# A change to a kernel

A Trainium2 kernel in Tile for eight cores. Each change is traced through the code before it is run; then its result is given, and at the end why.

## The inputs

From the reference program:

~~~python
D_MODEL = 1024
BATCH = 1
SEQ = 256
DEPTH = 2
EPS = 1e-6
D_FF = 4 * D_MODEL
CONV_CH = D_MODEL // 2
CONV_WIDTH = 31
ATTN_HEAD_DIM = 64
ATTN_HEADS = (D_MODEL // 2) // ATTN_HEAD_DIM
ATTN_WIDTH = ATTN_HEADS * ATTN_HEAD_DIM
MOBA_BLOCK = 256
MOBA_TOP_K = 3
MOBA_Q_CHUNK = 32
AB_IN_WIDTH = 2 * CONV_CH + 3 * ATTN_WIDTH
AB_OUT_WIDTH = CONV_CH + ATTN_WIDTH
LRU_WIDTH = D_MODEL
LRU_HEADS = 8
LRU_BLOCK = LRU_WIDTH // LRU_HEADS
LRU_CONV_WIDTH = 4
LRU_C = 8.0
N_EVEN = (DEPTH + 1) // 2
N_ODD = DEPTH // 2
kernel_name = "hybrid_conformer_moba_rglru_block"
_drawn_inputs = setup_float32
def setup_float32(seed: int = 0) -> dict:
    key = jax.random.key(0)
    ks = iter(jax.random.split(key, 32))
    f32 = jnp.float32
    def nrm(shape, fan_in):
        return jax.random.normal(next(ks), shape, f32) * (fan_in ** -0.5)
    def gain(shape):
        return 1.0 + 0.02 * jax.random.normal(next(ks), shape, f32)
    def bias(shape):
        return 0.01 * jax.random.normal(next(ks), shape, f32)
    x = jax.random.normal(next(ks), (BATCH, SEQ, D_MODEL), f32)
    a_c = jax.random.uniform(next(ks), (N_ODD, LRU_WIDTH), f32, 0.9, 0.999)
    a_base = a_c ** (1.0 / LRU_C)
    lam = jnp.log(a_base) - jnp.log1p(-a_base)
    return {
        "x": x,
        "mix_norm": gain((DEPTH, D_MODEL)),
        "mlp_norm": gain((DEPTH, D_MODEL)),
        "w_up": nrm((DEPTH, D_MODEL, D_FF), D_MODEL),
        "w_down": nrm((DEPTH, D_FF, D_MODEL), D_FF),
        "ab_w_in": nrm((N_EVEN, D_MODEL, AB_IN_WIDTH), D_MODEL),
        "ab_conv_w": nrm((N_EVEN, CONV_WIDTH, CONV_CH), CONV_WIDTH),
        "ab_ln_g": gain((N_EVEN, CONV_CH)),
        "ab_ln_b": bias((N_EVEN, CONV_CH)),
        "ab_w_out": nrm((N_EVEN, AB_OUT_WIDTH, D_MODEL), AB_OUT_WIDTH),
        "c_w_in": nrm((N_ODD, D_MODEL, 2 * LRU_WIDTH), D_MODEL),
        "c_conv_w": nrm((N_ODD, LRU_CONV_WIDTH, LRU_WIDTH), LRU_CONV_WIDTH),
        "c_conv_b": bias((N_ODD, LRU_WIDTH)),
        "c_w_r": nrm((N_ODD, LRU_HEADS, LRU_BLOCK, LRU_BLOCK), LRU_BLOCK),
        "c_b_r": bias((N_ODD, LRU_HEADS, LRU_BLOCK)),
        "c_w_i": nrm((N_ODD, LRU_HEADS, LRU_BLOCK, LRU_BLOCK), LRU_BLOCK),
        "c_b_i": bias((N_ODD, LRU_HEADS, LRU_BLOCK)),
        "c_lambda": lam,
        "c_w_out": nrm((N_ODD, LRU_WIDTH, D_MODEL), LRU_WIDTH),
        "final_norm": gain((D_MODEL,)),
    }
def setup_float32(seed=0):
    import zlib
    import numpy as np
    out = dict(_drawn_inputs(seed))
    spreads = {}
    factors = {'mix_norm': 2.85,
     'ab_ln_g': 14.1,
     'ab_ln_b': 27.884,
     'c_conv_b': 23.405,
     'c_b_r': 64.0,
     'c_b_i': 81.824,
     'final_norm': 23.476,
     'mlp_norm': 5.207}
    for name, (base, spread) in spreads.items():
        noise = np.random.default_rng([zlib.crc32(name.encode()), seed]).standard_normal(out[name].shape)
        drawn = base * np.exp(spread * noise) if base else spread * noise
        out[name] = __import__('jax').numpy.asarray(drawn.astype(out[name].dtype))
    for name, factor in factors.items():
        out[name] = (out[name] * factor).astype(out[name].dtype)
    return out
def setup_inputs():
    return {k: jnp.asarray(v).astype(jnp.bfloat16) for k, v in setup_float32(0).items()}
~~~

## The kernel

This version passes the check below.

~~~python
from concourse import mybir
import concourse.bass as bass
from concourse.masks import make_identity
AF = mybir.ActivationFunctionType
OP = mybir.AluOpType
AX = mybir.AxisListType
BF = mybir.dt.bfloat16
F32 = mybir.dt.float32
MESH = ("core_a", "core_b", "hbm")
GROUPS = [list(range(8))]
EPS = 1e-6
LOG_SET = "natural_log_exp_and_others"
def input_shard_spec():
    return {
        "w_up": (None, None, MESH),
        "w_down": (None, MESH, None),
        "ab_conv_w": (None, None, MESH),
        "ab_w_out": (None, None, "hbm"),
        "c_w_out": (None, None, "hbm"),
        "c_conv_w": (None, None, MESH),
        "c_conv_b": (None, MESH),
        "c_w_r": (None, MESH, None, None),
        "c_b_r": (None, MESH, None),
        "c_w_i": (None, MESH, None, None),
        "c_b_i": (None, MESH, None),
        "c_lambda": (None, MESH),
    }
def kernel(tc, ins, outs):
    with tc.sbuf_pool(name="sb", bufs=1) as sb, tc.psum_pool(name="ps", bufs=1) as psp:
        with tc.manual_schedule():
            body(tc, ins, outs, sb, psp)
def body(tc, ins, outs, sb, psp):
    nc = tc.nc
    V, S, P, T = nc.vector, nc.scalar, nc.gpsimd, nc.tensor
    out = outs[0]
    def st(shape, dt, name):
        return sb.tile(shape, dt, name=name)
    def bank(shape, dt, b, name):
        return psp.tile(shape, dt, name=name, tag="bank%d" % b)
    xs = st([128, 2, 1024], BF, "xs")
    nc.sync.dma_start(out=xs[:, 0, :], in_=ins["x"][0, 0:128, :])
    nc.scalar.dma_start(out=xs[:, 1, :], in_=ins["x"][0, 128:256, :])
    S.preload_act_table_set("exp_and_others")
    prA = st([16, 128], BF, "prA")
    nc.scalar.dma_start(out=prA[:], in_=ins["mix_norm"][:, :].rearrange("a (k p) -> (a k) p", p=128))
    prB = st([16, 128], BF, "prB")
    V.memset(prB[:], 0.0)
    prM = st([16, 128], BF, "prM")
    nc.scalar.dma_start(out=prB[0:15, :], in_=ins["ab_conv_w"][0, 0:30, :].rearrange("(j two) c -> j (two c)", two=2))
    nc.scalar.dma_start(out=prB[15:16, 0:64], in_=ins["ab_conv_w"][0, 30:31, :])
    pid = nc.sync.partition_id()
    half = pid % 2
    pidv = nc.vector.partition_id()
    halfv = pidv % 2
    win = st([128, 8, 5, 64], BF, "win")
    wsrc = ins["ab_w_in"][0].rearrange("(k p) (g c) -> p k g c", p=128, g=5)
    for g in (1, 0, 2, 3, 4):
        nc.sync.dma_start(out=win[:, :, g, :], in_=wsrc[:, :, g, bass.ds(pid * 64, 64)])
    nc.sync.dma_start(out=prM[:], in_=ins["mlp_norm"][:, :].rearrange("a (k p) -> (a k) p", p=128))
    lnp = st([128, 2, 4], BF, "lnp")
    nc.sync.dma_start(out=lnp[:, 0, :], in_=ins["ab_ln_g"][0].rearrange("(p b) -> p b", b=4))
    nc.sync.dma_start(out=lnp[:, 1, :], in_=ins["ab_ln_b"][0].rearrange("(p b) -> p b", b=4))
    xo = st([64, 512], BF, "xo")
    nc.sync.dma_start(out=xo[:], in_=ins["x"][0, bass.ds((pid // 2) * 64, 64), bass.ds(half * 512, 512)])
    wo0 = st([128, 8, 512], BF, "wo0")
    for h in (1, 0):
        for q in range(2):
            nc.sync.dma_start(
                out=wo0[:, 4 * h + 2 * q : 4 * h + 2 * q + 2, :],
                in_=ins["ab_w_out"][0, 512 * h : 512 * h + 512, :].rearrange("(p b) c -> p b c", b=4)[:, 2 * q : 2 * q + 2, :],
            )
    prC = st([8, 128], BF, "prC")
    nc.sync.dma_start(out=prC[0:4, :], in_=ins["c_conv_w"][0])
    for r, nm in ((4, "c_conv_b"), (7, "c_lambda")):
        nc.sync.dma_start(out=prC[r : r + 1, :], in_=ins[nm][:, :])
    for r, nm in ((5, "c_b_r"), (6, "c_b_i")):
        nc.sync.dma_start(out=prC[r : r + 1, :], in_=ins[nm][:, 0, :])
    wup = [st([128, 8, 512], BF, "wup%d" % i) for i in range(2)]
    wdn = [st([128, 4, 1024], BF, "wdn%d" % i) for i in range(2)]
    cwi = st([128, 8, 2, 128], BF, "cwi")
    wri = st([128, 2, 128], BF, "wri")
    wo1 = st([128, 8, 512], BF, "wo1")
    gf = st([128, 256], BF, "gf")
    gate_n = [0]
    def gate(t):
        P.memset(t, 0.0)
    def load_up(i, k0):
        nc.sync.dma_start(out=wup[i][:, k0 : k0 + 2, :], in_=ins["w_up"][i, 128 * k0 : 128 * k0 + 256, :].rearrange("(k p) c -> p k c", p=128))
    def load_dn(i, f):
        nc.sync.dma_start(out=wdn[i][:, f, :], in_=ins["w_down"][i, 128 * f : 128 * f + 128, :])
    def load_cwi():
        csrc = ins["c_w_in"][0].rearrange("(k p) (g c) -> p k g c", p=128, g=2)
        for g in (1, 0):
            for q in range(2):
                nc.sync.dma_start(out=cwi[:, 4 * q : 4 * q + 4, g, :], in_=csrc[:, 4 * q : 4 * q + 4, g, bass.ds(pid * 128, 128)])
        nc.sync.dma_start(out=wri[:, 0, :], in_=ins["c_w_r"][0, 0])
        nc.sync.dma_start(out=wri[:, 1, :], in_=ins["c_w_i"][0, 0])
    def load_wo1():
        for q in range(4):
            nc.sync.dma_start(out=wo1[:, 2 * q : 2 * q + 2, :], in_=ins["c_w_out"][0, 256 * q : 256 * q + 256, :].rearrange("(r p) c -> p r c", p=128))
    def load_gf():
        for q in range(4):
            nc.sync.dma_start(
                out=gf[32 * q : 32 * q + 32, :],
                in_=ins["final_norm"][256 * q : 256 * q + 256].partition_broadcast(32),
            )
    zc = st([64, 4, 2, 64], BF, "zc")
    ya = st([64, 4, 2, 64], BF, "ya")
    zcr = st([128, 4, 64], BF, "zcr")
    yar = st([128, 4, 64], BF, "yar")
    xg = [st([128, 4, 64], BF, "xg%d" % i) for i in range(2)]
    hx = [[st([128, 8, 64], BF, "hx%d_%d" % (i, p)) for p in range(4)] for i in range(2)]
    dn = [[st([128, 8, 2, 32], BF, "dn%d_%d" % (i, p)) for p in range(4)] for i in range(2)]
    dr = [[st([128, 8, 2, 32], BF, "dr%d_%d" % (i, p)) for p in range(4)] for i in range(2)]
    x2b = st([128, 8, 32], BF, "x2b")
    cx = st([128, 4, 8, 2, 32], BF, "cx")
    r2 = st([128, 32], F32, "r2")
    rb2 = st([128, 8, 32], F32, "rb2")
    yc = st([128, 4, 2, 64], BF, "yc")
    ycr = st([128, 8, 64], BF, "ycr")
    fo = st([128, 256], BF, "fo")
    fr = [st([32, 8, 256], BF, "fr%d" % q) for q in range(4)]
    shared = [zcr, yar, *hx[0], *hx[1], *dr[0], *dr[1], rb2, ycr, *fr, cx]
    with tc.collective(replica_groups=GROUPS, shared_outs=[t[:] for t in shared], sems=len(shared) + 3) as cc:
        sem_of = {id(t): s for t, s in zip(shared, cc.sems)}
        cx_sems = cc.sems[len(shared) - 1 :]
        def send(dst, src, pat, kind="rearrange", **kw):
            send_to(dst[:], sem_of[id(dst)], src, pat, kind, **kw)
        def send_to(dst, s, src, pat, kind="rearrange", **kw):
            inc = cc.remote_dma_broadcast_einops(dst, src, remote_sem=s, **{kind: pat}, **kw)
            cc.wait_inc(s, inc, acquire=[dst])
        idb = st([128, 128], BF, "idb")
        make_identity(nc, idb[:])
        onesb = st([128, 128], BF, "onesb")
        V.memset(onesb[:], 1.0)
        wrm = st([128, 512], BF, "wrm")
        V.memset(wrm[:], 0.0)
        nwarm = [0]
        def warm(n, cols=256):
            nwarm[0] += 1
            pwm = bank([128, 512], F32, 7, "pwm%d" % nwarm[0])
            for _ in range(n):
                T.matmul(pwm[:, 0:cols], onesb[:], wrm[:, 0:cols], start=True, stop=True)
        epst = st([128, 1], F32, "epst")
        V.memset(epst[:], EPS)
        nhalf = st([128, 2], F32, "nhalf")
        V.memset(nhalf[:], -0.5)
        quart = st([128, 1], F32, "quart")
        V.memset(quart[:], 0.25)
        stab = st([128, 8], F32, "stab")
        for h in range(8):
            V.memset(stab[:, h : h + 1], 2.0 ** -(h + 1))
        slope = st([128, 1], F32, "slope")
        V.tensor_copy(slope[:], stab[:, bass.ds(pidv, 1)])
        idf = st([128, 128], F32, "idf")
        V.tensor_copy(idf[:], idb[:])
        id2 = st([128, 64], F32, "id2")
        V.tensor_scalar(id2[0:64, :], idf[0:64, 0:64], 0.5, None, op0=OP.mult)
        V.tensor_scalar(id2[64:128, :], idf[64:128, 64:128], 0.5, None, op0=OP.mult)
        dist = st([128, 384], F32, "dist")
        P.iota(dist[:, 0:128], [[1, 128]], base=0, channel_multiplier=-1, allow_small_or_imprecise_dtypes=True)
        P.iota(dist[:, 128:384], [[1, 256]], base=-128, channel_multiplier=-1, allow_small_or_imprecise_dtypes=True)
        bias0 = st([128, 384], BF, "bias0")
        V.tensor_scalar(bias0[:], dist[:], slope[:], None, op0=OP.mult)
        bias = st([128, 384], BF, "bias")
        P.affine_select(bias[:, 0:128], bias0[:, 0:128], [[-1, 128]], OP.is_ge, -1e30, base=0, channel_multiplier=1)
        P.affine_select(bias[:, 128:384], bias0[:, 128:384], [[-1, 256]], OP.is_ge, -1e30, base=128, channel_multiplier=1)
        onesf = st([128, 128], F32, "onesf")
        P.memset(onesf[:], 1.0)
        onel = st([128, 128], BF, "onel")
        P.memset(onel[:], 1.0 / 512)
        z2 = st([128, 288], BF, "z2")
        P.memset(z2[:], 0.0)
        xp = st([128, 260], BF, "xp")
        P.memset(xp[:], 0.0)
        ssq = st([128, 3], F32, "ssq")
        junk0 = st([128, 1024], BF, "junk0")
        junk1 = st([128, 1024], BF, "junk1")
        S.activation(junk0[:], xs[:, 0, :], AF.Square, scale=1.0 / 32, accum_out=ssq[:, 0:1])
        S.activation(junk0[:, 0:512], xs[:, 1, 0:512], AF.Square, scale=1.0 / 32, accum_out=ssq[:, 1:2])
        V.scalar_tensor_tensor(
            junk1[:, 0:512], xs[:, 1, 512:1024], 1.0 / 1024, xs[:, 1, 512:1024], op0=OP.mult, op1=OP.mult, accum_out=ssq[:, 2:3]
        )
        rx = st([128, 2], F32, "rx")
        sse = st([128, 2], F32, "sse")
        P.tensor_tensor(sse[:, 0:1], ssq[:, 0:1], epst[:], op=OP.add)
        P.tensor_tensor(rx[:, 0:1], sse[:, 0:1], nhalf[:, 0:1], op=OP.pow)
        V.scalar_tensor_tensor(sse[:, 1:2], ssq[:, 1:2], EPS, ssq[:, 2:3], op0=OP.add, op1=OP.add)
        P.tensor_tensor(rx[:, 1:2], sse[:, 1:2], nhalf[:, 0:1], op=OP.pow)
        pxb = [bank([128, 3, 256], BF, b, "px%d" % b) for b in (0, 1, 5)]
        def px(k):
            return pxb[k // 3][:, k % 3, :]
        warm(5)
        prAT = st([128, 16], F32, "prAT")
        ppa = bank([128, 16], BF, 2, "ppa")
        prBT = st([128, 16], F32, "prBT")
        ppb = bank([128, 16], BF, 4, "ppb")
        for i in range(2):
            for k in range(8):
                T.transpose(px(k)[:, 128 * i : 128 * i + 128], xs[:, i, 128 * k : 128 * k + 128], idb[:])
            if i == 0:
                T.transpose(ppa[:], prA[:], idb[0:16, 0:16])
        T.transpose(ppb[:], prB[:], idb[0:16, 0:16])
        V.tensor_copy(prAT[:], ppa[:])
        V.tensor_copy(prBT[:], ppb[:])
        warm(4)
        def gmix(a, k):
            return prAT[:, 8 * a + k : 8 * a + k + 1]
        xt = st([128, 8, 256], BF, "xt")
        dg = st([128, 2, 128], F32, "dg")
        dve_k = (0, 1, 2, 6, 7)
        for k in range(8):
            if k in dve_k:
                V.tensor_scalar(xt[:, k, :], px(k), gmix(0, k), None, op0=OP.mult)
            else:
                S.activation(xt[:, k, :], px(k), AF.Copy, scale=gmix(0, k))
            if k in (1, 2):
                V.tensor_scalar(dg[:, k - 1, :], idf[:], rx[:, k - 1 : k], None, op0=OP.mult)
        dd = st([128, 16, 64], BF, "dd")
        P.tensor_tensor(
            dd[:],
            id2[:].unsqueeze(1).broadcast_to([128, 16, 64]),
            prBT[:].unsqueeze(2).broadcast_to([128, 16, 64]),
            op=OP.mult,
        )
        def gmlp(a, k):
            return prMT[:, 8 * a + k : 8 * a + k + 1]
        prMT = st([128, 16], F32, "prMT")
        def scale_w(w, k, g, eng):
            if eng is S:
                S.activation(w, w, AF.Copy, scale=g)
            else:
                eng.tensor_scalar(w, w, g, None, op0=OP.mult)
        def scale_up(i, k, eng):
            scale_w(wup[i][:, k, :], k, gmlp(i, k), eng)
        korder = (0, 3, 1, 4, 2, 5, 6, 7)
        pvg = bank([128, 256], F32, 3, "pvg")
        for n, k in enumerate(korder):
            T.matmul(pvg[:], win[:, k, 0:2, :], xt[:, k, :], start=(n == 0), stop=(n == 7))
        prb = bank([128, 256], F32, 6, "prb")
        for i in range(2):
            T.matmul(prb[:, 128 * i : 128 * i + 128], onesf[:], dg[:, i, :], start=True, stop=True)
        rbx = st([128, 256], F32, "rbx")
        S.copy(rbx[:], prb[:])
        pqk = bank([128, 256], F32, 4, "pqk")
        for k in range(8):
            T.matmul(pqk[:], win[:, k, 2:4, :], xt[:, k, :], start=(k == 0), stop=(k == 7))
        psc = bank([128, 384], F32, 5, "psc")
        gt = st([64, 256], F32, "gt")
        V.tensor_tensor(gt[:], pvg[64:128, :], rbx[64:128, :], op=OP.mult)
        S.activation(gt[:], gt[:], AF.Tanh, scale=0.5)
        vt = st([64, 256], F32, "vt")
        V.tensor_tensor(vt[:], pvg[0:64, :], rbx[0:64, :], op=OP.mult)
        qT = st([64, 256], BF, "qT")
        kT = st([64, 256], BF, "kT")
        for h in range(2):
            hs_ = slice(128 * h, 128 * h + 128)
            V.scalar_tensor_tensor(z2[0:64, 30 + 128 * h : 158 + 128 * h], gt[:, hs_], 1.0, vt[:, hs_], op0=OP.add, op1=OP.mult)
            V.scalar_tensor_tensor(z2[64:128, 29 + 128 * h : 157 + 128 * h], gt[:, hs_], 1.0, vt[:, hs_], op0=OP.add, op1=OP.mult)
        V.scalar_tensor_tensor(qT[:], pqk[0:64, :], 0.125, rbx[0:64, :], op0=OP.mult, op1=OP.mult)
        V.tensor_tensor(kT[:], pqk[64:128, :], rbx[64:128, :], op=OP.mult)
        T.matmul(psc[:, 0:128], idb[:], bias[:, 0:128], start=True, stop=False, skip_group_check=True)
        T.matmul(psc[:, 128:384], idb[:], bias[:, 128:384], start=False, stop=False, skip_group_check=True)
        pv = bank([128, 2, 64], F32, 2, "pv")
        for i in range(2):
            for k in range(8):
                T.matmul(pv[:, i, :], xt[:, k, 128 * i : 128 * i + 128], win[:, k, 4, :], start=(k == 0), stop=(k == 7))
        vb = st([128, 2, 64], BF, "vb")
        for i in range(2):
            S.activation(vb[:, i, :], pv[:, i, :], AF.Copy, scale=rx[:, i : i + 1])
        S.preload_act_table_set(LOG_SET)
        pxo = bank([128, 4, 64], BF, 1, "pxo")
        for k in range(4):
            T.transpose(pxo[:, k, :], xo[:, 128 * k : 128 * k + 128], idb[0:64, 0:64])
        ppm = bank([128, 16], BF, 3, "ppm")
        T.transpose(ppm[:], prM[:], idb[0:16, 0:16])
        xres = st([128, 4, 64], F32, "xres")
        S.copy(xres[:], pxo[:])
        S.copy(prMT[:], ppm[:])
        lnf = st([128, 2, 4], F32, "lnf")
        S.copy(lnf[:], lnp[:])
        pcv = [bank([64, 128], F32, b, "pcv%d" % b) for b in (6, 0)]
        def dup_half(dst, src, h, eng):
            d = dst[:, 2 * h : 2 * h + 2, :, :]
            a = src[:].rearrange("p (s t) -> p s t", s=2).unsqueeze(2).broadcast_to([64, 2, 2, 64])
            if eng is S:
                S.copy(d, a)
            else:
                V.tensor_copy(d, a)
        for h in range(2):
            for j in range(16):
                T.matmul(pcv[h][:], dd[:, j, :], z2[:, 128 * h + 2 * j : 128 * h + 2 * j + 128], start=(j == 0), stop=(j == 15))
            dup_half(zc, pcv[h], h, (V, S)[h])
        T.matmul(psc[:, 128:384], qT[:, 128:256], kT[:], start=False, stop=True, skip_group_check=True)
        T.matmul(psc[:, 0:128], qT[:, 0:128], kT[:, 0:128], start=False, stop=True, skip_group_check=True)
        send(zcr, zc[:].rearrange("p s d t -> p (s d) t"), "R (a b) S t -> S (R a) b t", sizes={"b": 4})
        gate(wup[0][0:1, 0, 0:1])
        for k0 in (0, 4, 2, 6):
            load_up(0, k0)
        nmx = st([128, 2], F32, "nmx")
        sm = st([128, 2], F32, "sm")
        rs = st([128, 2], F32, "rs")
        pe = st([128, 384], BF, "pe")
        sl = (slice(0, 128), slice(128, 384))
        for i in (1, 0):
            V.tensor_reduce(nmx[:, i : i + 1], psc[:, sl[i]], axis=AX.X, op=OP.max, negate=True)
            S.activation(pe[:, sl[i]], psc[:, sl[i]], AF.Exp, bias=nmx[:, i : i + 1], accum_out=sm[:, i : i + 1])
        warm(6)
        zsq = st([128, 4, 64], BF, "zsq")
        V.tensor_tensor(zsq[:], zcr[:], zcr[:], op=OP.mult)
        pst = bank([128, 2, 64], F32, 2, "pst")
        pst2 = bank([128, 64], F32, 6, "pst2")
        for b in range(4):
            T.matmul(pst[:, 0, :], onel[:], zcr[:, b, :], start=(b == 0), stop=(b == 3))
        for b in range(4):
            T.matmul(pst2[:], onel[:], zsq[:, b, :], start=(b == 0), stop=(b == 3))
        mu = st([128, 64], F32, "mu")
        var = st([128, 64], F32, "var")
        ppt = bank([128, 3, 128], BF, 1, "ppt")
        pt = st([128, 3, 128], BF, "pt")
        zd = st([128, 4, 64], F32, "zd")
        rstd = st([128, 64], F32, "rstd")
        def bc_b(ap):
            return ap.unsqueeze(1).broadcast_to([128, 4, 64])
        def probs(i):
            V.tensor_scalar(pe[:, sl[i]], pe[:, sl[i]], rs[:, i : i + 1], None, op0=OP.mult)
            for j in ((1, 2), (0,))[1 - i]:
                T.transpose(ppt[:, j, :], pe[:, 128 * j : 128 * j + 128], idb[:])
        V.tensor_copy(mu[:], pst[:, 0, :])
        P.tensor_tensor(zd[:], zcr[:], bc_b(mu[:]), op=OP.subtract)
        P.tensor_tensor(zd[:], zd[:], lnf[:, 0, :].unsqueeze(2).broadcast_to([128, 4, 64]), op=OP.mult)
        V.reciprocal(rs[:, 1:2], sm[:, 1:2])
        V.tensor_tensor(var[:], mu[:], mu[:], op=OP.mult)
        probs(1)
        V.tensor_tensor(var[:], pst2[:], var[:], op=OP.subtract)
        V.reciprocal(rs[:, 0:1], sm[:, 0:1])
        V.tensor_scalar(var[:], var[:], 0.0, None, op0=OP.max)
        probs(0)
        S.activation(rstd[:], var[:], AF.Ln, bias=epst[:])
        S.activation(rstd[:], rstd[:], AF.Exp, scale=-0.5)
        S.preload_act_table_set("silu_and_others")
        V.tensor_copy(pt[:], ppt[:])
        warm(4)
        po = [bank([64, 128], F32, b, "po%d" % b) for b in (3, 4)]
        T.matmul(po[1][:], vb[:, 0, :], pt[:, 1, :], start=True, stop=False)
        T.matmul(po[1][:], vb[:, 1, :], pt[:, 2, :], start=False, stop=True)
        T.matmul(po[0][:], vb[:, 0, :], pt[:, 0, :], start=True, stop=True)
        dup_half(ya, po[1], 1, S)
        dup_half(ya, po[0], 0, S)
        send(yar, ya[:].rearrange("p s d t -> p (s d) t"), "R (a b) S t -> S (R a) b t", sizes={"b": 4})
        gate(wdn[0][0:1, 0, 0:1])
        for f in (0, 1):
            load_dn(0, f)
        V.tensor_tensor(zd[:], zd[:], bc_b(rstd[:]), op=OP.mult)
        V.tensor_tensor(zd[:], zd[:], lnf[:, 1, :].unsqueeze(2).broadcast_to([128, 4, 64]), op=OP.add)
        ycv = st([128, 4, 64], BF, "ycv")
        S.activation(ycv[:], zd[:], AF.Silu)
        for k in (0, 4):
            scale_up(0, k, V)
        warm(6)
        def out_proj(i, w, rhs_of, groups, res, before=None):
            pw = [bank([128, 64], F32, (0, 5, 2, 4)[m], "pw%d_%d" % (i, m)) for m in range(4)]
            for gi, grp in enumerate(groups):
                if gi and before:
                    before()
                for m in range(4):
                    for n, kt in enumerate(grp):
                        T.matmul(
                            pw[m][:], w[:, kt, 128 * m : 128 * m + 128], rhs_of(kt),
                            start=(gi == 0 and n == 0), stop=(gi == len(groups) - 1 and n == len(grp) - 1),
                        )
                    if gi == len(groups) - 1:
                        V.tensor_tensor(xg[i][:, m, :], pw[m][:], res[:, m, :], op=OP.add)
                        send(hx[i][m], xg[i][:, m, :], "R p t -> S p R t", "repeat")
        def own_x1(i):
            x1 = st([128, 2, 4, 32], F32, "x1_%d" % i)
            for m in range(4):
                V.tensor_copy(x1[:, :, m, :], hx[i][m][:, bass.ds((pidv // 2) * 2, 2), bass.ds(halfv * 32, 32)])
            return x1[:].rearrange("p a m t -> p (a m) t")
        def up(i):
            pz = [bank([128, 256], F32, (1, 3, 4, 6)[f], "pz%d_%d" % (i, f)) for f in range(4)]
            hid = [st([128, 256], BF, "hid%d_%d" % (i, f)) for f in range(4)]
            ks = [(0, 0), (4, 1), (1, 0), (5, 1), (2, 0), (6, 1), (3, 0), (7, 1)]
            def mm(f, n):
                k, c = ks[n]
                T.matmul(
                    pz[f][:],
                    wup[i][:, k, 128 * f : 128 * f + 128],
                    hx[i][k % 4][:, c::2, :],
                    start=(n == 0),
                    stop=(n == 7),
                )
            for n in range(4):
                for f in range(4):
                    mm(f, n)
            x1 = own_x1(i)
            sq = st([128, 8, 32], BF, "sq1_%d" % i)
            P.tensor_tensor(sq[:], x1, x1, op=OP.mult)
            for f in range(4):
                for n in range(4, 8):
                    mm(f, n)
                rl = st([128, 256], F32, "rl%d_%d" % (i, f))
                S.activation(rl[:], pz[f][:], AF.Relu)
                V.scalar_tensor_tensor(hid[f][:], pz[f][:], 0.0, rl[:], op0=OP.max, op1=OP.mult)
            return hid, x1, sq
        def down(i, hid, x1, sq, extra):
            pd = {}
            def mm(m, f):
                if f == 0:
                    pd[m] = bank([128, 256], F32, (0, 5, 7, 1, 3, 4, 6, 0)[m], "pd%d_%d" % (i, m))
                T.matmul(pd[m][:], wdn[i][:, f, 128 * m : 128 * m + 128], hid[f][:], start=(f == 0), stop=(f == 3))
            def evac(m):
                src = pd[m][:].rearrange("p (s t) -> p s t", s=8)
                dst = dn[i][m // 2][:, :, m % 2, :]
                if m % 2 == 0:
                    S.copy(dst, src)
                else:
                    V.tensor_copy(dst, src)
                    send(dr[i][m // 2], dn[i][m // 2][:], "R p S m t -> S p R m t")
            for f in range(4):
                for m in range(4):
                    mm(m, f)
            vv = st([128, 32], F32, "vv%d" % i)
            rq = st([128, 32], F32, "rq%d" % i)
            xm = st([128, 8, 32], F32, "xm%d" % i)
            pm = bank([128, 32], F32, 2, "pm%d" % i)
            for k in range(8):
                T.matmul(pm[:], onesb[:], sq[:, k, :], start=(k == 0), stop=(k == 7))
            for m in range(4):
                evac(m)
            V.tensor_scalar(vv[:], pm[:], 1.0 / 1024, EPS, op0=OP.mult, op1=OP.add)
            V.tensor_tensor(xm[:], x1, bc_m(vv[:], 8), op=OP.mult)
            for m in range(4, 8):
                for f in range(4):
                    mm(m, f)
                evac(m)
                if m == 5:
                    V.reciprocal(rq[:], vv[:])
                if m < 7:
                    extra(m)
            return rq, xm
        def reduce_piece(i, p, xm):
            psu = bank([128, 2, 32], F32, (2, 5, 1, 3)[p], "psu%d_%d" % (i, p))
            if p == 3:
                T.matmul(psu[:], idf[:], xm[:, 2 * p : 2 * p + 2, :], start=True, stop=False)
            for r in range(8):
                T.matmul(psu[:], idb[:], dr[i][p][:, r, :, :], start=(p < 3 and r == 0), stop=(p == 3 and r == 7))
            if p < 3:
                T.matmul(psu[:], idf[:], xm[:, 2 * p : 2 * p + 2, :], start=False, stop=True)
            return psu
        def bc_m(ap, n):
            return ap.unsqueeze(1).broadcast_to([128, n, 32])
        def rhs0(kt):
            return ycv[:, kt, :] if kt < 4 else yar[:, kt - 4, :]
        out_proj(0, wo0, rhs0, ((4, 5, 6, 7), (0, 1, 2, 3)), xres, lambda: warm(6))
        gate(wdn[0][0:1, 2, 0:1])
        for f in (2, 3):
            load_dn(0, f)
        load_cwi()
        for k in (1, 5, 2, 6, 3, 7):
            scale_up(0, k, S if k in (5, 3) else V)
        S.preload_act_table_set(LOG_SET)
        prCT = st([128, 8], F32, "prCT")
        ppc = bank([128, 8], BF, 1, "ppc")
        T.transpose(ppc[:], prC[:], idb[0:8, 0:8])
        V.tensor_copy(prCT[:], ppc[:])
        warm(8)
        hid, x1, sq = up(0)
        lam = prCT[:, 7:8]
        ch = st([128, 4], F32, "ch")
        bh = st([128, 2], F32, "bh")
        dc = st([128, 4, 128], BF, "dc")
        V.tensor_scalar(ch[:, 0:1], lam, -1.0, 0.0, op0=OP.mult, op1=OP.max)
        V.scalar_tensor_tensor(ch[:, 1:2], lam, -1.0, lam, op0=OP.mult, op1=OP.min)
        V.tensor_scalar(bh[:], prCT[:, 5:7], 0.5, None, op0=OP.mult)
        S.activation(ch[:, 2:3], ch[:, 1:2], AF.Exp)
        S.activation(ch[:, 2:3], ch[:, 2:3], AF.Ln, bias=1.0)
        def extra0(m):
            ks = ((0, 1, 2), (3, 4, 5), (6, 7))[m - 4]
            for k in ks:
                scale_w(cwi[:, k, :, :], k, gmix(1, k), S if k in (1, 4) else V)
        rq, xm = down(0, hid, x1, sq, extra0)
        V.tensor_tensor(ch[:, 2:3], ch[:, 2:3], ch[:, 0:1], op=OP.add)
        V.tensor_scalar(ch[:, 3:4], ch[:, 2:3], -4.0, None, op0=OP.mult)
        P.tensor_tensor(
            dc[:],
            idf[:].unsqueeze(1).broadcast_to([128, 4, 128]),
            prCT[:, 0:4].unsqueeze(2).broadcast_to([128, 4, 128]),
            op=OP.mult,
        )
        sq2 = st([128, 8, 32], BF, "sq2")
        pxr = bank([128, 256], F32, 4, "pxr")
        pg = bank([128, 256], F32, 6, "pg")
        pm2 = bank([128, 32], F32, 0, "pm2")
        def cmm(p):
            for g, ps in ((1, pxr), (0, pg)):
                for k in (2 * p, 2 * p + 1):
                    T.matmul(ps[:], cwi[:, k, g, :], cx[:, p, :, k % 2, :], start=(k == 0), stop=(k == 7))
        def smm(p):
            for k in (2 * p, 2 * p + 1):
                T.matmul(pm2[:], onesb[:], sq2[:, k, :], start=(k == 0), stop=(k == 7))
        for p in range(4):
            psu = reduce_piece(0, p, xm)
            if p >= 2:
                smm(p - 2)
            if p < 3:
                warm(1)
            ms = slice(2 * p, 2 * p + 2)
            V.tensor_tensor(x2b[:, ms, :], psu[:], bc_m(rq[:], 2), op=OP.mult)
            send_to(cx[:, p], cx_sems[p], x2b[:, ms, :], "R p m t -> S p R m t", "repeat")
            S.activation(sq2[:, ms, :], x2b[:, ms, :], AF.Square, scale=1.0 / 32)
        smm(2)
        cmm(0)
        smm(3)
        S.activation(r2[:], pm2[:], AF.Ln, bias=epst[:])
        S.activation(r2[:], r2[:], AF.Exp, scale=-0.5)
        S.preload_act_table_set("exp_and_others")
        send(rb2, r2[:], "R p t -> S p R t", "repeat")
        gate(wo1[0:1, 0, 0:1])
        load_wo1()
        for k0 in (0, 4, 2, 6):
            load_up(1, k0)
        load_gf()
        cmm(1)
        cmm(2)
        cmm(3)
        warm(3)
        rbf = rb2[:].rearrange("p r t -> p (r t)")
        gh = st([128, 256], F32, "gh")
        xc = st([128, 256], BF, "xc")
        gs = st([128, 256], F32, "gs")
        sg = st([128, 2, 256], F32, "sg")
        aa = st([128, 256], F32, "aa")
        a2 = st([128, 256], F32, "a2")
        mt = st([128, 256], F32, "mt")
        ix = st([128, 256], F32, "ix")
        gg = st([128, 256], BF, "gg")
        hs = [st([128, 128], (F32, BF)[h], "hs%d" % h) for h in range(2)]
        pc4 = [bank([128, 128], F32, b, "pc4_%d" % b) for b in (2, 0)]
        pri = [bank([128, 2, 128], F32, b, "pri%d" % b) for b in (5, 1)]
        C0 = 2.0 * 0.7978845608028654
        C1 = C0 * 4 * 0.044715
        H = (slice(0, 128), slice(128, 256))
        for h in range(2):
            V.tensor_tensor(xp[:, 3 + 128 * h : 131 + 128 * h], pxr[:, H[h]], rbf[:, H[h]], op=OP.mult)
            for j in range(4):
                T.matmul(pc4[h][:], dc[:, j, :], xp[:, j + 128 * h : j + 128 * h + 128], start=(j == 0), stop=(j == 3))
        V.scalar_tensor_tensor(gh[:], pg[:], 0.5, rbf, op0=OP.mult, op1=OP.mult)
        P.tensor_tensor(gs[:], gh[:], gh[:], op=OP.mult)
        for h in range(2):
            V.tensor_scalar(xc[:, H[h]], pc4[h][:], prCT[:, 4:5], None, op0=OP.add)
            for j in range(2):
                T.matmul(pri[h][:, j, :], wri[:, j, :], xc[:, H[h]], start=True, stop=True)
        warm(24)
        for h in range(2):
            S.activation(sg[:, 0, H[h]], pri[h][:, 0, :], AF.Tanh, scale=0.5, bias=bh[:, 0:1])
            S.activation(sg[:, 1, H[h]], pri[h][:, 1, :], AF.Tanh, scale=0.5, bias=bh[:, 1:2])
            S.activation(aa[:, H[h]], sg[:, 0, H[h]], AF.Exp, scale=ch[:, 3:4], bias=ch[:, 3:4])
            if h == 0:
                V.scalar_tensor_tensor(gs[:], gs[:], C0 / C1, gh[:], op0=OP.add, op1=OP.mult)
            V.scalar_tensor_tensor(ix[:, H[h]], sg[:, 1, H[h]], 1.0, xc[:, H[h]], op0=OP.add, op1=OP.mult)
            V.tensor_tensor(a2[:, H[h]], aa[:, H[h]], aa[:, H[h]], op=OP.mult)
            if h == 0:
                S.activation(gs[:], gs[:], AF.Tanh, scale=C1)
        S.preload_act_table_set("sqrt_and_others")
        V.scalar_tensor_tensor(gg[:], gs[:], 1.0, gh[:], op0=OP.add, op1=OP.mult)
        for h in range(2):
            S.activation(mt[:, H[h]], a2[:, H[h]], AF.Sqrt, scale=-0.25, bias=quart[:])
        dup = lambda t: t.rearrange("p (s t) -> p s t", s=2).unsqueeze(2).broadcast_to([128, 2, 2, 64])
        for h in range(2):
            V.tensor_tensor(ix[:, H[h]], ix[:, H[h]], mt[:, H[h]], op=OP.mult)
        for h in range(2):
            V.tensor_tensor_scan(
                hs[h][:], aa[:, H[h]], ix[:, H[h]], 0.0 if h == 0 else hs[0][:, 127:128], op0=OP.mult, op1=OP.add
            )
        for h in range(2):
            V.tensor_tensor(yc[:, 2 * h : 2 * h + 2, :, :], dup(hs[h][:]), dup(gg[:, H[h]]), op=OP.mult)
        send(ycr, yc[:].rearrange("p s d t -> p (s d) t"), "R p S t -> S p R t")
        res1 = st([128, 4, 64], F32, "res1")
        for a in range(2):
            V.tensor_copy(
                res1[:, 2 * a : 2 * a + 2, :].rearrange("p m (r t) -> p m r t", r=2),
                cx[:, bass.ds(halfv * 2 + a, 1), bass.ds((pidv // 2) * 2, 2), :, :].rearrange("p o r m t -> p (o m) r t"),
            )
        for k in (0, 4, 2, 6):
            scale_up(1, k, V)
        for k in (1, 5, 3, 7):
            scale_up(1, k, S)
        warm(24)
        out_proj(1, wo1, lambda kt: ycr[:, kt, :], (range(8),), res1)
        gate(wdn[1][0:1, 0, 0:1])
        for f in range(4):
            load_dn(1, f)
        warm(8)
        hid, x3, sq3 = up(1)
        rq, xm = down(1, hid, x3, sq3, lambda m: None)
        pft = bank([128, 256], BF, 4, "pft")
        pms = bank([128, 1], F32, 6, "pms")
        sq4 = st([128, 8, 4, 32], BF, "sq4")
        x4 = st([128, 8, 32], BF, "x4")
        def fin_t(p):
            for mi in range(2):
                T.transpose(pft[32 * p : 32 * p + 32, 128 * mi : 128 * mi + 128], x4[:, 2 * p + mi, :], idb[:])
        def fin_s(p):
            for m in (2 * p, 2 * p + 1):
                T.matmul(pms[:], sq4[:, m, :, :], onesb[:, 0:1], start=(m == 0), stop=(m == 7))
        for p in range(4):
            psu = reduce_piece(1, p, xm)
            if p >= 2:
                fin_t(p - 2)
                fin_s(p - 2)
            ms = slice(2 * p, 2 * p + 2)
            V.tensor_tensor(x4[:, ms, :], psu[:], bc_m(rq[:], 2), op=OP.mult)
            S.activation(sq4[:, ms, :, :], x4[:, ms, :].unsqueeze(2).broadcast_to([128, 2, 4, 32]), AF.Square, scale=1.0 / 32)
        for p in (2, 3):
            fin_t(p)
            fin_s(p)
        rf = st([128, 1], F32, "rf")
        S.activation(rf[:], pms[:], AF.Sqrt, bias=epst[:])
        V.reciprocal(rf[:], rf[:])
        V.scalar_tensor_tensor(fo[:], pft[:], rf[:], gf[:], op0=OP.mult, op1=OP.mult)
        for q in range(4):
            send(fr[q], fo[32 * q : 32 * q + 32, :], "R p c -> S p R c", "repeat")
        for q in range(4):
            (nc.sync, nc.scalar)[q % 2].dma_start(
                out=out[0, :, 256 * q : 256 * q + 256].rearrange("(r t) c -> t r c", t=32),
                in_=fr[q][:],
            )
~~~

## The check

Each version is built for the chip and then run in the instruction-level simulator with its race detector on. The run must end, and the outputs must be finite and agree with the reference within bounds. A version can fail by a data race, a semaphore race, a deadlock, NaN or inf, wrong values, a read of memory that it has not written, or a refusal by the build. The simulator fills memory that was never written with NaN and refuses most reads of bytes that still belong to an earlier tile. Tile gives a tile its slot at its first write; tiles of one tag take their slots in the order in which the code first writes them, while other ready work may be reordered; a deadlock over slots is found when the kernel is built.

## Change 1, to the kernel above

~~~diff
--- before.py
+++ after.py
@@ -170,9 +170,8 @@
         onel = st([128, 128], BF, "onel")
         P.memset(onel[:], 1.0 / 512)
         z2 = st([128, 288], BF, "z2")
-        P.memset(z2[:], 0.0)
+        V.memset(z2[:], 0.0)
         xp = st([128, 260], BF, "xp")
-        P.memset(xp[:], 0.0)
         ssq = st([128, 3], F32, "ssq")
         junk0 = st([128, 1024], BF, "junk0")
         junk1 = st([128, 1024], BF, "junk1")
@@ -187,9 +186,9 @@
         P.tensor_tensor(rx[:, 0:1], sse[:, 0:1], nhalf[:, 0:1], op=OP.pow)
         V.scalar_tensor_tensor(sse[:, 1:2], ssq[:, 1:2], EPS, ssq[:, 2:3], op0=OP.add, op1=OP.add)
         P.tensor_tensor(rx[:, 1:2], sse[:, 1:2], nhalf[:, 0:1], op=OP.pow)
-        pxb = [bank([128, 3, 256], BF, b, "px%d" % b) for b in (0, 1, 5)]
+        pxb = [bank([128, 3, 256], BF, b, "px%d" % b) for b in (0, 1, 5, 3)]
         def px(k):
-            return pxb[k // 3][:, k % 3, :]
+            return pxb[3][:, 0, :] if k == 7 else pxb[k // 3][:, k % 3, :]
         warm(5)
         prAT = st([128, 16], F32, "prAT")
         ppa = bank([128, 16], BF, 2, "ppa")
@@ -202,20 +201,31 @@
                 T.transpose(ppa[:], prA[:], idb[0:16, 0:16])
         T.transpose(ppb[:], prB[:], idb[0:16, 0:16])
         V.tensor_copy(prAT[:], ppa[:])
-        V.tensor_copy(prBT[:], ppb[:])
-        warm(4)
+        warm(3)
         def gmix(a, k):
             return prAT[:, 8 * a + k : 8 * a + k + 1]
         xt = st([128, 8, 256], BF, "xt")
         dg = st([128, 2, 128], F32, "dg")
-        dve_k = (0, 1, 2, 6, 7)
-        for k in range(8):
-            if k in dve_k:
+        prb = bank([128, 256], F32, 6, "prb")
+        rbx = st([128, 256], F32, "rbx")
+        def xt_evac(k, eng):
+            if eng is S:
+                S.activation(xt[:, k, :], px(k), AF.Copy, scale=gmix(0, k))
+            else:
                 V.tensor_scalar(xt[:, k, :], px(k), gmix(0, k), None, op0=OP.mult)
-            else:
-                S.activation(xt[:, k, :], px(k), AF.Copy, scale=gmix(0, k))
-            if k in (1, 2):
-                V.tensor_scalar(dg[:, k - 1, :], idf[:], rx[:, k - 1 : k], None, op0=OP.mult)
+        for k in (3, 4, 5):
+            xt_evac(k, S)
+        xt_evac(0, V)
+        V.tensor_scalar(dg[:, 0, :], idf[:], rx[:, 0:1], None, op0=OP.mult)
+        V.tensor_copy(prBT[:], ppb[:])
+        xt_evac(1, V)
+        V.tensor_scalar(dg[:, 1, :], idf[:], rx[:, 1:2], None, op0=OP.mult)
+        xt_evac(2, V)
+        xt_evac(6, V)
+        for i in range(2):
+            T.matmul(prb[:, 128 * i : 128 * i + 128], onesf[:], dg[:, i, :], start=True, stop=True)
+        S.copy(rbx[:], prb[:])
+        xt_evac(7, S)
         dd = st([128, 16, 64], BF, "dd")
         P.tensor_tensor(
             dd[:],
@@ -234,14 +244,9 @@
         def scale_up(i, k, eng):
             scale_w(wup[i][:, k, :], k, gmlp(i, k), eng)
         korder = (0, 3, 1, 4, 2, 5, 6, 7)
-        pvg = bank([128, 256], F32, 3, "pvg")
+        pvg = bank([128, 256], F32, 2, "pvg")
         for n, k in enumerate(korder):
             T.matmul(pvg[:], win[:, k, 0:2, :], xt[:, k, :], start=(n == 0), stop=(n == 7))
-        prb = bank([128, 256], F32, 6, "prb")
-        for i in range(2):
-            T.matmul(prb[:, 128 * i : 128 * i + 128], onesf[:], dg[:, i, :], start=True, stop=True)
-        rbx = st([128, 256], F32, "rbx")
-        S.copy(rbx[:], prb[:])
         pqk = bank([128, 256], F32, 4, "pqk")
         for k in range(8):
             T.matmul(pqk[:], win[:, k, 2:4, :], xt[:, k, :], start=(k == 0), stop=(k == 7))
@@ -261,7 +266,7 @@
         V.tensor_tensor(kT[:], pqk[64:128, :], rbx[64:128, :], op=OP.mult)
         T.matmul(psc[:, 0:128], idb[:], bias[:, 0:128], start=True, stop=False, skip_group_check=True)
         T.matmul(psc[:, 128:384], idb[:], bias[:, 128:384], start=False, stop=False, skip_group_check=True)
-        pv = bank([128, 2, 64], F32, 2, "pv")
+        pv = bank([128, 2, 64], F32, 0, "pv")
         for i in range(2):
             for k in range(8):
                 T.matmul(pv[:, i, :], xt[:, k, 128 * i : 128 * i + 128], win[:, k, 4, :], start=(k == 0), stop=(k == 7))
@@ -279,7 +284,7 @@
         S.copy(prMT[:], ppm[:])
         lnf = st([128, 2, 4], F32, "lnf")
         S.copy(lnf[:], lnp[:])
-        pcv = [bank([64, 128], F32, b, "pcv%d" % b) for b in (6, 0)]
+        pcv = [bank([64, 128], F32, b, "pcv%d" % b) for b in (6, 3)]
         def dup_half(dst, src, h, eng):
             d = dst[:, 2 * h : 2 * h + 2, :, :]
             a = src[:].rearrange("p (s t) -> p s t", s=2).unsqueeze(2).broadcast_to([64, 2, 2, 64])
~~~

### Trace

1. The diff, in order.
- Hunk 1: `z2` is cleared by `V.memset` instead of `P.memset`; the line `P.memset(xp[:], 0.0)` is deleted; `xp` is `[128, 260]` BF in the SBUF pool.
- Hunk 2: `pxb` gains a fourth tile in bank 3, and `px(7)` goes there.
- Hunk 3: `warm(4)` becomes `warm(3)`; the `xt` evacuations are reordered over V and S; `prBT` is copied later; `prb` (bank 6) and `rbx` move ahead of `dd`.
- Hunk 4: `pvg` moves from bank 3 to bank 2; the old `prb`/`rbx` lines go.
- Hunk 5: `pv` moves from bank 2 to bank 0.
- Hunk 6: `pcv[1]` moves from bank 0 to bank 3.

2. `z2` clear on V. The memset has an SBUF target of 288 BF columns, legal on V. Later writers are the `scalar_tensor_tensor` lines into columns 30..285 (rows 0..63) and 29..284 (rows 64..127), also on V. The matmul reads run from `128*h + 2*j`: h=0, j=0 reads 0..127; h=1, j=15 reads 158..285. The padding is inside the cleared tile. V's queue is in order, and Tile tracks the write-after-write and the PE read. This closes.

3. Deleted clear of `xp`. Who else writes `xp`? The only remaining writer printed is `V.tensor_tensor(xp[:, 3 + 128 * h : 131 + 128 * h], pxr[:, H[h]], rbf[:, H[h]], op=OP.mult)`. For h=0 it writes columns 3..130, and for h=1 columns 131..258. Columns 0, 1, 2 and 259 have no writer.

4. Who reads those columns? The line is `T.matmul(pc4[h][:], dc[:, j, :], xp[:, j + 128 * h : j + 128 * h + 128], ...)`.
- h=0, j=0 reads 0..127: columns 0, 1, 2 unwritten.
- h=0, j=1 reads 1..128: columns 1, 2 unwritten.
- h=0, j=2 reads 2..129: column 2 unwritten.
- h=0, j=3 reads 3..130: all written.
- h=1, j=0 reads 128..255, and j=3 reads 131..258: all written.

Column 259 is never read. The three left columns were the causal conv's zero history, and the deleted memset was their only source.

5. Could another tile's value stand there instead? The SBUF pool has `bufs=1`, and `st` passes a distinct name for every tile, so `xp` has a slot of its own. The slot is taken at the V multiply, and the left three columns are never written before or after. The simulator fills such bytes with NaN. No schedule changes this, because no instruction writes them.

6. How far does it go? Column t of `pc4[0]` sums `dc[:, j, :]` against `xp[:, j + t]`, so columns t=0, 1, 2 take NaN on every output row, since zero weights off the diagonal times NaN are still NaN. Then `xc[:, H[0]]`, `ix` and `aa` take it, and `V.tensor_tensor_scan` starting at t=0 carries it through all later positions. No mask or max on that path removes it before `ycr`. Both the first read and the final result are bad.

7. Bank 3, does the new order hold? First writes are `px3` (transpose of k=7), `ppm`, `pcv[1]`, then `po[0]`. `px3` is read last by `xt_evac(7, S)`; `ppm` by `S.copy(prMT[:], ppm[:])`; `pcv[1]` by `dup_half(zc, pcv[h], h, (V, S)[h])` on S. The PE writes them in that code order, and each reader stands on S ahead of the next write's need. The chain closes with no cycle.

8. Bank 2: `ppa` is read by `V.tensor_copy(prAT[:], ppa[:])`, then comes `pvg`, read by the `gt` and `vt` multiplies on V, then `pst`, written after the softmax's max and Exp lines. Bank 0: `px0` is emptied by V for k=0, 1, 2, then `pv` is read by the two `vb` activations on S, then `pw0_0`. Bank 6: `prb`, read by `S.copy(rbx[:], prb[:])`, then `pcv[0]`, then `pst2`. Bank 4: `ppb`, read by the later `prBT` copy, then `pqk`. All are ordered by Tile's slot release.

9. Can the reordered queues deadlock? V needs `rx[:, 0:1]` and `rx[:, 1:2]` from P before the `dg` lines. P needs `ssq` from S and V, and those stand before the evacuations. The PE's `prb` matmuls need both `dg` slices, `S.copy(rbx...)` needs `prb`, and `xt_evac(7, S)` follows. `pvg` comes after `prb` on the PE and takes k=7 last in `korder`. V's `gt` needs `rbx`, and nothing V does before `gt` waits on S's copy. No edge turns back.

10. Are the moved accumulations sound? `pvg` opens with `start=True` alone in bank 2, so it clears its own bits. `pv` opens two groups in bank 0, the second after the first has stopped. The Trainium skill's PSUM page says a starting matmul clears written-bits over the bank and not data, so the finished first half keeps its sums. `prb`'s two halves are single matmuls. `px5` now holds only k=6, and its other slices are never read. `prBT` is written on V before `dd` reads it on P. These close.

11. Weighing. The bank moves and queue order hold up. The certain fault, met on every schedule, is the matmul `h=0, j=0` reading columns 0..2 of `xp` with no writer left. NaN in the outputs is its consequence and comes later; the read itself comes first. The forecast is a failure by a read of never-written memory, with NaN as the way it would show.

Verdict before the run: it reads memory that it has not written, or goes out of bounds (chance of passing: 2 in 100).

### Result

The version read memory that it had not written, or went out of bounds.

~~~text
concourse.bass_interp.WorkerFailure: Worker process crashed during simulation: 1 (exit code 1), 2 (exit code 1), 3 (exit code 1), 4 (exit code 1), 6 (exit code 1), 8 (exit code 1)
Worker 1 raised RuntimeError: Attempt to read data for sbuf tensor xp_241 (id: 80) accessed memory that's partially uninitialized
(The other workers' errors are in this exception's `raised`, and on stderr.)
~~~

## Trying a fix

Steps 3 and 4 found this fault: the tensor `xp_241` of worker 1's message is the tile `xp`, and the partially uninitialized part is columns 0 to 2, read by the `pc4` matmuls of h=0. A repair must zero those columns before these matmuls; the change's move of the `z2` clear to V can stay.

~~~diff
--- before.py
+++ after.py
@@ -173,4 +173,5 @@
         V.memset(z2[:], 0.0)
         xp = st([128, 260], BF, "xp")
+        P.memset(xp[:], 0.0)
         ssq = st([128, 3], F32, "ssq")
         junk0 = st([128, 1024], BF, "junk0")
~~~

The clear gives columns 0 to 2 their zeros and precedes V's two writes of columns 3 to 258, which Tile orders behind it. No tile is added, so the SBUF total stays. What remains is what the first fault hid: the bank moves and the new order of evacuations. Each tile of banks 0, 2, 3 and 6 has its last reader before the next first write needs it, and the accumulation groups keep their starts, so a pass is likely. Chance of passing: 90 in 100.

The patched version passed the check.

The pass confirms that clearing `xp` closes the refused read, and that the kept bank moves and evacuation order hold together in the simulator; none of these hunks was tested alone, and the patched version was not run on a chip. The patch cures the fault. It gives up one part of the change, the deletion of the `xp` clear: that memset is back on P ahead of the `sse` and `rx` work. The `z2` clear stays on V.

## Why change 1 failed

The rule comes from the check and the printed code: bytes that a plain matmul reads must have been written before they are read. Before the change, the memset of the whole tile supplied the three zeros of the causal convolution's history, which no data write covers.

A chip could be harmed too: no instruction sets those columns, so the first three convolution positions would take leftover bytes and the scan would carry any error on; not run.

The trace in hindsight. Steps 3 and 4 decided it, and their columns and reads hold when recounted. One clause of step 11 is false: the fault showed as a refused read, not as NaN. Step 6's NaN path through `xc` and the scan was not run, since the simulator stopped at the read. The failing version was built, so it had no deadlock over slots. The patched version keeps every bank move and the new queue order, with `ppm` still in bank 3, and its pass shows that they neither deadlock nor clash in the simulator. No step rested on left-out lines.

To carry over. When a change deletes a memset of a padded buffer, list the columns that the remaining writers cover and compare them with the widest shifted read, including the history columns before the first data column.
